# Expert-gate one-hot construction laid out token-major, with the first norm's scratch moved into the gate pool's rotating buffers

A Trainium2 kernel in Tile, reviewed for correctness before it was run.

## The reference

~~~python
import math
import jax, jax.numpy as jnp
from jax import lax
import numpy as np
D_MODEL = 1024
BATCH = 1
SEQ = 1024
DEPTH = 1
HEAD_DIM = 64
N_Q_HEADS = 8
N_KV_HEADS = 2
GROUP = N_Q_HEADS // N_KV_HEADS
ATTN_WIDTH = N_Q_HEADS * HEAD_DIM
KV_WIDTH = N_KV_HEADS * HEAD_DIM
WINDOW = 128
BLOCK = 128
ROT_DIM = HEAD_DIM // 4
ROPE_THETA = 500000.0
CONV_WIDTH = D_MODEL - ATTN_WIDTH
CONV_K = 3
PROJ_WIDTH = ATTN_WIDTH + 2 * KV_WIDTH + 3 * CONV_WIDTH
MIX_WIDTH = ATTN_WIDTH + CONV_WIDTH
N_KEYS = 128
N_EXPERTS = N_KEYS * N_KEYS
PEER_HEADS = 8
PEER_QDIM = 256
PEER_HALF = PEER_QDIM // 2
PEER_TOPK = 16
PEER_CHUNK = 128
DN_ALPHA = (2.0 * DEPTH) ** 0.25
DN_BETA = (8.0 * DEPTH) ** -0.25
LN_EPS = 1e-5
kernel_name = "hymba_swa_sink_shortconv_peer_deepnorm"
def layer_norm(x, g, b):
    xf = x.astype(jnp.float32)
    mu = jnp.mean(xf, axis=-1, keepdims=True)
    xc = xf - mu
    var = jnp.mean(xc * xc, axis=-1, keepdims=True)
    return (xc * lax.rsqrt(var + LN_EPS) * g + b).astype(x.dtype)
def rope_tables(positions, dtype):
    inv_freq = ROPE_THETA ** (-jnp.arange(0, ROT_DIM, 2, dtype=jnp.float32) / ROT_DIM)
    ang = positions.astype(jnp.float32)[..., None] * inv_freq
    return jnp.cos(ang)[:, :, None, :].astype(dtype), jnp.sin(ang)[:, :, None, :].astype(dtype)
def partial_rope(t, cos, sin):
    r1 = t[..., :ROT_DIM // 2]
    r2 = t[..., ROT_DIM // 2:ROT_DIM]
    return jnp.concatenate([r1 * cos - r2 * sin, r2 * cos + r1 * sin, t[..., ROT_DIM:]], axis=-1)
def sliding_window_attention_sinks(q, k, v, sinks):
    B, S = q.shape[0], q.shape[1]
    nb = S // BLOCK
    qb = q.reshape(B, nb, BLOCK, N_KV_HEADS, GROUP, HEAD_DIM)
    pad = ((0, 0), (BLOCK, 0), (0, 0), (0, 0))
    kp = jnp.pad(k, pad).reshape(B, nb + 1, BLOCK, N_KV_HEADS, HEAD_DIM)
    vp = jnp.pad(v, pad).reshape(B, nb + 1, BLOCK, N_KV_HEADS, HEAD_DIM)
    kc = jnp.concatenate([kp[:, :-1], kp[:, 1:]], axis=2)
    vc = jnp.concatenate([vp[:, :-1], vp[:, 1:]], axis=2)
    s = jnp.einsum('bnqhgd,bnkhd->bnhgqk', qb, kc).astype(jnp.float32) * (HEAD_DIM ** -0.5)
    qi = jnp.arange(BLOCK)[:, None]
    kj = jnp.arange(2 * BLOCK)[None, :]
    diff = qi + BLOCK - kj
    band = (diff >= 0) & (diff < WINDOW)
    key_abs = jnp.arange(nb)[:, None, None] * BLOCK + kj[None] - BLOCK
    mask = band[None] & (key_abs >= 0)
    s = jnp.where(mask[None, :, None, None], s, -jnp.inf)
    sink = sinks.astype(jnp.float32).reshape(N_KV_HEADS, GROUP)[None, None, :, :, None, None]
    m = jnp.maximum(jnp.max(s, axis=-1, keepdims=True), sink)
    p = jnp.exp(s - m)
    p = p / (jnp.sum(p, axis=-1, keepdims=True) + jnp.exp(sink - m))
    o = jnp.einsum('bnhgqk,bnkhd->bnqhgd', p.astype(v.dtype), vc)
    return o.reshape(B, S, ATTN_WIDTH)
def causal_depthwise_conv3(u, w):
    up = jnp.pad(u, ((0, 0), (CONV_K - 1, 0), (0, 0)))
    return up[:, :-2] * w[0] + up[:, 1:-1] * w[1] + up[:, 2:] * w[2]
def hybrid_mixer(h, cos, sin, w_in, b_in, attn_sinks, conv_w, w_out, b_out):
    B, S, _ = h.shape
    proj = h @ w_in + b_in
    o1 = ATTN_WIDTH
    o2 = o1 + KV_WIDTH
    o3 = o2 + KV_WIDTH
    o4 = o3 + CONV_WIDTH
    o5 = o4 + CONV_WIDTH
    q = proj[..., :o1].reshape(B, S, N_Q_HEADS, HEAD_DIM)
    k = proj[..., o1:o2].reshape(B, S, N_KV_HEADS, HEAD_DIM)
    v = proj[..., o2:o3].reshape(B, S, N_KV_HEADS, HEAD_DIM)
    gate_b = proj[..., o3:o4]
    gate_c = proj[..., o4:o5]
    xc = proj[..., o5:]
    q = partial_rope(q, cos, sin)
    k = partial_rope(k, cos, sin)
    y_attn = sliding_window_attention_sinks(q, k, v, attn_sinks)
    y_conv = gate_b * causal_depthwise_conv3(gate_c * xc, conv_w)
    y = jnp.concatenate([y_attn, y_conv], axis=-1)
    return y @ w_out + b_out
def peer_ffn(h, w_pq, sub_keys1, sub_keys2, u_experts, v_experts):
    B, S, D = h.shape
    T = B * S
    xt = h.reshape(T, D)
    q = (xt @ w_pq).reshape(T, PEER_HEADS, PEER_QDIM)
    s1 = jnp.einsum('thd,nd->thn', q[..., :PEER_HALF], sub_keys1)
    s2 = jnp.einsum('thd,nd->thn', q[..., PEER_HALF:], sub_keys2)
    v1, i1 = lax.top_k(s1, PEER_TOPK)
    v2, i2 = lax.top_k(s2, PEER_TOPK)
    cand = (v1[..., :, None] + v2[..., None, :]).reshape(T, PEER_HEADS, PEER_TOPK * PEER_TOPK)
    sc, pos = lax.top_k(cand, PEER_TOPK)
    e = (jnp.take_along_axis(i1, pos // PEER_TOPK, axis=-1) * N_KEYS
         + jnp.take_along_axis(i2, pos % PEER_TOPK, axis=-1))
    g = jax.nn.softmax(sc.astype(jnp.float32), axis=-1).astype(h.dtype)
    nc = T // PEER_CHUNK
    kk = PEER_HEADS * PEER_TOPK
    xs = xt.reshape(nc, PEER_CHUNK, D)
    es = e.reshape(nc, PEER_CHUNK, kk)
    gs = g.reshape(nc, PEER_CHUNK, kk)
    def chunk(args):
        xc, ec, gc = args
        u = jnp.take(u_experts, ec, axis=0)
        a = jax.nn.gelu(jnp.einsum('tkd,td->tk', u, xc), approximate=False)
        vv = jnp.take(v_experts, ec, axis=0)
        return jnp.einsum('tk,tkd->td', gc * a, vv)
    out = lax.map(chunk, (xs, es, gs))
    return out.reshape(B, S, D)
def setup_inputs(seed: int = 0) -> dict:
    key = jax.random.key(seed)
    ks = jax.random.split(key, 20)
    f32 = jnp.float32
    nrm = lambda k, shape, scale: jax.random.normal(k, shape, f32) * scale
    x = jax.random.normal(ks[0], (BATCH, SEQ, D_MODEL), f32)
    offs = jax.random.randint(ks[1], (BATCH, 1), 0, 1024, dtype=jnp.int32)
    positions = (jnp.arange(SEQ, dtype=jnp.int32)[None, :] + offs).astype(jnp.int32)
    return {
        "x": x,
        "positions": positions,
        "w_in": nrm(ks[2], (DEPTH, D_MODEL, PROJ_WIDTH), D_MODEL ** -0.5),
        "b_in": nrm(ks[3], (DEPTH, PROJ_WIDTH), 0.02),
        "attn_sinks": nrm(ks[4], (DEPTH, N_Q_HEADS), 0.5),
        "conv_w": nrm(ks[5], (DEPTH, CONV_K, CONV_WIDTH), CONV_K ** -0.5),
        "w_out": nrm(ks[6], (DEPTH, MIX_WIDTH, D_MODEL), MIX_WIDTH ** -0.5 * DN_BETA),
        "b_out": nrm(ks[7], (DEPTH, D_MODEL), 0.02),
        "ln1_g": 1.0 + nrm(ks[8], (DEPTH, D_MODEL), 0.02),
        "ln1_b": nrm(ks[9], (DEPTH, D_MODEL), 0.02),
        "w_pq": nrm(ks[10], (DEPTH, D_MODEL, PEER_HEADS * PEER_QDIM), D_MODEL ** -0.5),
        "sub_keys1": nrm(ks[11], (DEPTH, N_KEYS, PEER_HALF), PEER_HALF ** -0.5),
        "sub_keys2": nrm(ks[12], (DEPTH, N_KEYS, PEER_HALF), PEER_HALF ** -0.5),
        "u_experts": nrm(ks[13], (DEPTH, N_EXPERTS, D_MODEL), D_MODEL ** -0.5),
        "v_experts": nrm(ks[14], (DEPTH, N_EXPERTS, D_MODEL), (PEER_HEADS * PEER_TOPK) ** -0.5 * DN_BETA),
        "ln2_g": 1.0 + nrm(ks[15], (DEPTH, D_MODEL), 0.02),
        "ln2_b": nrm(ks[16], (DEPTH, D_MODEL), 0.02),
    }
def reference(x, positions, w_in, b_in, attn_sinks, conv_w, w_out, b_out, ln1_g, ln1_b,
              w_pq, sub_keys1, sub_keys2, u_experts, v_experts, ln2_g, ln2_b):
    cos, sin = rope_tables(positions, x.dtype)
    h = x
    for l in range(DEPTH):
        mix = hybrid_mixer(h, cos, sin, w_in[l], b_in[l], attn_sinks[l], conv_w[l], w_out[l], b_out[l])
        h = layer_norm(DN_ALPHA * h + mix, ln1_g[l], ln1_b[l])
        ff = peer_ffn(h, w_pq[l], sub_keys1[l], sub_keys2[l], u_experts[l], v_experts[l])
        h = layer_norm(DN_ALPHA * h + ff, ln2_g[l], ln2_b[l])
    return h
_drawn_inputs = setup_inputs
def setup_inputs(seed=0):
    import zlib
    import numpy as np
    out = dict(_drawn_inputs(seed))
    spreads = {}
    factors = {'b_in': 4.243,
     'attn_sinks': 8.0,
     'b_out': 3.563,
     'ln1_g': 2.957,
     'ln1_b': 2.812,
     'sub_keys1': 2.698,
     'sub_keys2': 2.703,
     'u_experts': 2.924,
     'ln2_g': 2.865,
     'ln2_b': 2.858}
    for name, (base, spread) in spreads.items():
        noise = np.random.default_rng([zlib.crc32(name.encode()), seed]).standard_normal(out[name].shape)
        drawn = base * np.exp(spread * noise) if base else spread * noise
        out[name] = __import__('jax').numpy.asarray(drawn.astype(out[name].dtype))
    for name, factor in factors.items():
        out[name] = (out[name] * factor).astype(out[name].dtype)
    return out
~~~

## The kernel before

This version passed the check below.

~~~python
import math
from contextlib import ExitStack
import numpy as np
import concourse.bacc as bacc
import concourse.bass as bass
import concourse.tile as tile
from concourse import mybir
from concourse.bass_utils import run_bass_kernel_spmd
from concourse.masks import make_identity
from concourse._compat import with_exitstack
F32 = mybir.dt.float32
F32R = mybir.dt.float32r
F16 = mybir.dt.float16
BF16 = mybir.dt.bfloat16
I32 = mybir.dt.int32
U32 = mybir.dt.uint32
AF = mybir.ActivationFunctionType
ALU = mybir.AluOpType
AX = mybir.AxisListType
PS = bass.MemoryType.PSUM
DR = bass.MemoryType.DRAM
P = 128
T = 1024
D = 1024
NJ = D // P
NB = T // P
HD = 64
NQH = 8
NH = 8
TOPK = 16
ROT = 16
ALPHA = 2.0 ** 0.25
EPS = 1e-5
NEG = -1.0e30
LOW = -3.0e38
MAGIC = 12582912.0
INV_FREQ = [float(np.float32(500000.0 ** (-i / ROT))) for i in range(0, ROT, 2)]
GROUPS = [[0, 1], [2, 3], [4, 5], [6, 7]]
DENSE = [0, 1, 2, 3, 4]
ROWS = [5, 6, 7]
D0 = DENSE[0]
ND = len(DENSE)
TD = ND * P
HALVES = [256, TD - 256] if TD > 512 else [TD]
NMAX = max(len(g) for g in GROUPS) * P
NC = 128
QUAD = 4
TG = 32
OT = 8
HB = 64
GSCALE = 2.0 ** 15
NGATHER = 4
TK = 6
ORDER = (0, 1)
AHEAD = 8
NW = 5
WIDTH = [TOPK // (a + 1) for a in range(TOPK)]
START = [sum(WIDTH[:a]) for a in range(TOPK)]
NCAND = sum(WIDTH)
def _pieces(value, bits, count):
    out = []
    for i in range(count - 1):
        m, e = math.frexp(value)
        p = math.ldexp(math.floor(m * 2 ** bits), e - bits)
        out.append(p)
        value -= p
    out.append(float(np.float32(value)))
    return out
@with_exitstack
def block_kernel(ctx: ExitStack, tc: tile.TileContext, d, out):
    nc = tc.nc
    act = nc.scalar.activation
    V = nc.vector
    G = nc.gpsimd
    const = ctx.enter_context(tc.tile_pool(name="const", bufs=1))
    dram = ctx.enter_context(tc.tile_pool(name="dram", bufs=1, space=DR))
    keep = ctx.enter_context(tc.tile_pool(name="keep", bufs=1))
    h1d = dram.tile([NB, P, D], F32, name="h1d")
    hTd = dram.tile([2, P, NJ, TD], F32, name="hTd")
    gd = dram.tile([TD // TG, P, NC, TG], F32, name="gd")
    ident = const.tile([P, P], F32, name="ident")
    make_identity(nc, ident)
    idx, gw, e12 = {}, {}, {}
    def layer_norm(o, src, par, small, sums=None):
        s = small.tile([P, 8], F32, name="lnst", bufs=2)
        junk = small.tile([P, D], F16, name="junk")
        if sums is None:
            act(junk, src, AF.Copy, accum_out=s[:, 0:1])
        else:
            V.tensor_reduce(s[:, 0:1], sums, axis=AX.X, op=ALU.add)
        V.tensor_scalar(s[:, 1:2], s[:, 0:1], -1.0 / D, None, op0=ALU.mult)
        act(junk, src, AF.Square, bias=s[:, 1:2], accum_out=s[:, 2:3])
        V.tensor_scalar(s[:, 3:4], s[:, 2:3], 1.0 / D, EPS, op0=ALU.mult, op1=ALU.add)
        act(s[:, 4:5], s[:, 3:4], AF.Sqrt)
        V.reciprocal(s[:, 5:6], s[:, 4:5])
        V.tensor_tensor(s[:, 6:7], s[:, 5:6], s[:, 5:6], op=ALU.mult)
        V.tensor_tensor(s[:, 6:7], s[:, 6:7], s[:, 3:4], op=ALU.mult)
        V.tensor_scalar(s[:, 6:7], s[:, 6:7], -0.5, 1.5, op0=ALU.mult, op1=ALU.add)
        V.tensor_tensor(s[:, 5:6], s[:, 5:6], s[:, 6:7], op=ALU.mult)
        V.scalar_tensor_tensor(o, src, s[:, 1:2], par[0], op0=ALU.add, op1=ALU.mult)
        V.scalar_tensor_tensor(o, o, s[:, 5:6], par[1], op0=ALU.mult, op1=ALU.add)
    def split(dh, dl, src, eng=nc.vector):
        act(dh, src, AF.Copy)
        eng.tensor_tensor(dl, src, dh.bitcast(F32), op=ALU.subtract)
    ln2d = d["lnp"].rearrange("(o a) e -> o a e", o=1)
    tk = ctx.enter_context(tc.tile_pool(name="tk", bufs=1))
    with ExitStack() as s1:
        p1 = s1.enter_context(tc.tile_pool(name="p1", bufs=1))
        gb = s1.enter_context(tc.tile_pool(name="gb", bufs=1))
        p2 = s1.enter_context(tc.tile_pool(name="p2", bufs=1))
        pk = s1.enter_context(tc.tile_pool(name="pk", bufs=2, space=PS))
        pm = s1.enter_context(tc.tile_pool(name="pm", bufs=2, space=PS))
        pt = s1.enter_context(tc.tile_pool(name="pt", bufs=2, space=PS))
        bias = p1.tile([P, 26], F32, name="bias")
        nc.sync.dma_start(bias, d["bias"])
        def topk16(vals, inds, src, scr, n):
            V.max(vals[:, 0:8], src)
            V.max_index(inds[:, 0:8], vals[:, 0:8], src)
            V.match_replace(scr[:, :n], vals[:, 0:8], src, LOW)
            V.max(vals[:, 8:16], scr[:, :n])
            V.max_index(inds[:, 8:16], vals[:, 8:16], scr[:, :n])
        def tree(m, o):
            V.tensor_tensor(m[:, :, 0:8], m[:, :, 0:8], m[:, :, 8:16], op=ALU.add)
            V.tensor_tensor(m[:, :, 0:4], m[:, :, 0:4], m[:, :, 4:8], op=ALU.add)
            V.tensor_tensor(m[:, :, 0:2], m[:, :, 0:2], m[:, :, 2:4], op=ALU.add)
            V.tensor_tensor(o, m[:, :, 0], m[:, :, 1], op=ALU.add)
        def gates_of_all(tb, e1, e2, g):
            f3 = gb.tile([P, 3, P], F32, name="f3")
            ei = gb.tile([P, P], I32, name="ei")
            V.tensor_copy(f3[:, 0], e1.rearrange("p h k -> p (h k)"))
            V.tensor_copy(ei, e2.rearrange("p h k -> p (h k)"))
            V.tensor_scalar(ei, ei, 7, None, op0=ALU.bitwise_and)
            V.tensor_copy(f3[:, 2], ei)
            V.tensor_tensor(f3[:, 1], e2.rearrange("p h k -> p (h k)"), f3[:, 2], op=ALU.subtract)
            tp = pk.tile([P, 4, P], F32, name="pk")
            for i in range(3):
                nc.tensor.transpose(tp[:, i], f3[:, i], ident)
            nc.tensor.transpose(tp[:, 3], g.rearrange("p h k -> p (h k)"), ident)
            iT = gb.tile([P, 5, P], F16, name="iT", bufs=2)
            act(iT[:, 0:3], tp[:, 0:3], AF.Copy)
            act(iT[:, 3], tp[:, 3], AF.Copy, scale=GSCALE)
            V.scalar_tensor_tensor(iT[:, 4], tp[:, 3], GSCALE, iT[:, 3], op0=ALU.mult, op1=ALU.subtract)
            def wide(o, i, n, step, t0):
                wshp = [P, n, HB // OT, OT]
                V.tensor_tensor(o.rearrange("p n (a t) -> p n a t", t=OT),
                                iT[:, i, t0:t0 + HB].rearrange("p (a t) -> p a t", t=OT)[:, None].to_broadcast(wshp),
                                keys[:, 0:n * step:step, None, :].to_broadcast(wshp), op=ALU.is_equal)
            shp = [P, P, OT]
            for t0 in range(0, P, TG):
                if t0 % HB == 0:
                    da = gb.tile([P, 16, HB], F16, name="da")
                    wide(da, 1, 16, 8, t0)
                    db = gb.tile([P, 3, 8, HB], F16, name="db")
                    wide(db[:, 0], 2, 8, 1, t0)
                    for i in (1, 2):
                        V.tensor_tensor(db[:, i], db[:, 0], iT[:, 2 + i, None, t0:t0 + HB].to_broadcast([P, 8, HB]),
                                        op=ALU.mult)
                st = [gb.tile([P, NC // 2, TG], F32, name="st", bufs=3) for _ in range(2)]
                for t1 in range(t0, t0 + TG, OT):
                    ts = slice(t1, t1 + OT)
                    td = slice(t1 % HB, t1 % HB + OT)
                    def mk(name):
                        return gb.tile(shp, F16, name=name, tag="hot", bufs=4)
                    o1, oh, ol = mk("o1"), mk("oh"), mk("ol")
                    V.tensor_tensor(o1, iT[:, 0, None, ts].to_broadcast(shp), keys, op=ALU.is_equal)
                    for o, i in ((oh, 1), (ol, 2)):
                        V.tensor_tensor(o.rearrange("p (a b) t -> p a b t", b=8),
                                        da[:, :, None, td].to_broadcast([P, 16, 8, OT]),
                                        db[:, i, None, :, td].to_broadcast([P, 16, 8, OT]), op=ALU.mult)
                    for t2 in range(0, OT, 4):
                        ps = pk.tile([P, 4, P], F32, name="pk")
                        for t in range(4):
                            nc.tensor.matmul(ps[:, t], oh[:, :, t2 + t], o1[:, :, t2 + t], start=True, stop=False)
                            nc.tensor.matmul(ps[:, t], ol[:, :, t2 + t], o1[:, :, t2 + t], start=False, stop=True)
                        tt = t1 - t0 + t2
                        for z in range(2):
                            act(st[z][:, :, tt:tt + 4].rearrange("p n t -> p t n"),
                                ps[:, :, z * 64:(z + 1) * 64], AF.Copy, scale=1.0 / GSCALE)
                    yield
                for z in range(2):
                    nc.sync.dma_start(gd[((tb - D0) * P + t0) // TG, :, z * 64:(z + 1) * 64], st[z])
        def product_keys(tb, v16, i16):
            cand = tk.tile([P, NH, NCAND], F32, name="cand")
            for a in range(8):
                w = WIDTH[a]
                V.tensor_tensor(cand[:, :, START[a]:START[a] + w], v16[:, 1, :, 0:w],
                                v16[:, 0, :, a:a + 1].to_broadcast([P, NH, w]), op=ALU.add)
            V.tensor_tensor(cand[:, :, START[8]:], v16[:, 0, :, 8:16],
                            v16[:, 1, :, 0:1].to_broadcast([P, NH, 8]), op=ALU.add)
            sc = tk.tile([P, NH, TOPK], F32, name="sc")
            pi = tk.tile([P, NH, TOPK], U32, name="pi")
            scr = tk.tile([P, P], F32, name="scr2", bufs=2)
            for h in range(NH):
                topk16(sc[:, h], pi[:, h], cand[:, h], scr, NCAND)
                if h % 2:
                    yield
            g = (keep if tb in ROWS else tk).tile([P, NH, TOPK], F32, name=f"g{tb}" if tb in ROWS else "g")
            V.tensor_tensor(g, sc, sc[:, :, 0:1].to_broadcast([P, NH, TOPK]), op=ALU.subtract)
            act(g, g, AF.Exp)
            gs = tk.tile([P, NH], F32, name="gs")
            V.tensor_reduce(gs, g, axis=AX.X, op=ALU.add)
            V.reciprocal(gs, gs)
            V.tensor_tensor(g, g, gs[:, :, None].to_broadcast([P, NH, TOPK]), op=ALU.mult)
            pf = tk.tile([P, NH, TOPK], F16, name="pf")
            V.tensor_copy(pf, pi)
            fi = tk.tile([P, 2, NH, TOPK], F16, name="fi")
            V.tensor_copy(fi, i16)
            df = tk.tile([P, 2, NH, TOPK], F16, name="df")
            V.tensor_copy(df[:, :, :, 0:1], fi[:, :, :, 0:1])
            V.tensor_tensor(df[:, :, :, 1:], fi[:, :, :, 1:], fi[:, :, :, :-1], op=ALU.subtract)
            e1 = tk.tile([P, NH, TOPK], F16, name="e1")
            e2 = tk.tile([P, NH, TOPK], F16, name="e2")
            HH = NH // 2
            for q in range(2):
                hs = slice(q * HH, (q + 1) * HH)
                shp = [P, HH, TOPK, TOPK]
                def mk(name):
                    return tk.tile(shp, F16, name=name, tag="dec", bufs=4)
                x1, x2 = mk("x1"), mk("x2")
                act(x1, df[:, 0, hs, :, None].to_broadcast(shp), AF.Copy)
                act(x2, df[:, 1, hs, :, None].to_broadcast(shp), AF.Copy)
                ge = mk("ge")
                V.tensor_tensor(ge, pf[:, hs, None, :].to_broadcast(shp), thr[:, None].to_broadcast(shp), op=ALU.is_ge)
                V.tensor_tensor(x1, x1, ge, op=ALU.mult)
                tree(x1, e1[:, hs])
                yield
                V.tensor_tensor(ge, ge, dst[:, None].to_broadcast(shp), op=ALU.mult)
                b = tk.tile([P, HH, TOPK], F16, name="b")
                tree(ge, b)
                V.tensor_tensor(b, pf[:, hs], b, op=ALU.subtract)
                yield
                g2 = mk("g2")
                V.tensor_tensor(g2, b[:, :, None, :].to_broadcast(shp), rnk[:, None].to_broadcast(shp), op=ALU.is_ge)
                V.tensor_tensor(x2, x2, g2, op=ALU.mult)
                tree(x2, e2[:, hs])
                yield
            e12[tb] = (e1, e2)
            gw[tb] = g
            if tb in ROWS:
                ef = tk.tile([P, NH, TOPK], F32, name="ef")
                V.scalar_tensor_tensor(ef, e1, 128.0, e2, op0=ALU.mult, op1=ALU.add)
                ix = keep.tile([P, NH * TOPK], I32, name=f"ix{tb}")
                V.tensor_copy(ix, ef.rearrange("p h k -> p (h k)"))
                idx[tb] = ix
            else:
                yield from gates_of_all(tb, e1, e2, g)
        NM = NMAX
        kT = p1.tile([P, 2, P + NM], F32, name="kT")
        utail = p1.tile([P, 4, 2], F32, name="utail")
        V.memset(utail, 0.0)
        vprev = None
        best = {}
        side = iter(())
        loads = []
        def weights(c):
            raw = p2.tile([P, NJ, P], F32, name="raw", tag="raw", bufs=4)
            loads.append(nc.sync.dma_start(raw, d["wall"][c]))
            wh = p2.tile([P, NJ, P], F32R, name="wh", bufs=2)
            wl = p2.tile([P, NJ, P], F32R, name="wl", bufs=2)
            split(wh, wl, raw, G)
            return wh, wl
        def project(c, mov, n, w=None):
            wh, wl = w or weights(c)
            ps = pm.tile([P, 512], F32, name="mm")
            mh, ml = mov
            for j in range(NJ):
                for i, (w, m) in enumerate(((wh, mh), (wh, ml), (wl, mh))):
                    nc.tensor.matmul(ps[:, :n], w[:, j], m[:, j, :n], start=(j == 0 and i == 0),
                                     stop=(j == NJ - 1 and i == 2))
            next(side, None)
            if c % 3:
                next(side, None)
            return ps
        def spans(gi):
            blocks = GROUPS[gi]
            return blocks, len(blocks), len(blocks) * P, blocks[0] * P
        def rows_in(gi):
            blocks, nb, n, t0 = spans(gi)
            first = weights(0)
            xh = p2.tile([P, NJ, NM], F32R, name="xh", tag="T", bufs=4)
            xl = p2.tile([P, NJ, NM], F32R, name="xl", tag="T", bufs=4)
            for j in range(0, NJ, 2):
                raw = p2.tile([P, 2, NM], F32, name="rawx", tag="raw", bufs=4)
                nc.sync.dma_start(raw[:, :, :n], d["xT"][:, j:j + 2, t0:t0 + n])
                split(xh[:, j:j + 2, :n], xl[:, j:j + 2, :n], raw[:, :, :n])
            qkv = p1.tile([P, nb, 768], F32, name="qkv", tag="qkv")
            for c in range(6):
                ps = project(c, (xh, xl), n, None if c else first)
                cT = p2.tile([P, NM], F32, name="cT", bufs=2)
                act(cT[:, :n], ps[:, :n], AF.Identity, bias=bias[:, c:c + 1])
                tp = pt.tile([P, 4, P], F32, name="tp")
                for b in range(nb):
                    nc.tensor.transpose(tp[:, b], cT[:, b * P:(b + 1) * P], ident)
                act(qkv[:, :, c * P:(c + 1) * P], tp[:, :nb], AF.Copy)
            return xh, xl, qkv
        def scores(gi, b, qkv):
            tb = GROUPS[gi][b]
            if b == 0 and gi:
                last = P * len(GROUPS[gi - 1])
                V.tensor_copy(kT[:, :, 0:P], kT[:, :, last:last + P])
            qk = qkv[:, b, 0:640].rearrange("p (h e) -> p h e", e=HD)
            ra = p1.tile([P, 10, ROT], F32, name="ra", bufs=2)
            rb = p1.tile([P, 10, ROT], F32, name="rb", bufs=2)
            V.tensor_tensor(ra, qk[:, :, 0:ROT], cs[:, tb:tb + 1].to_broadcast([P, 10, ROT]), op=ALU.mult)
            V.tensor_tensor(rb, qk[:, :, 0:ROT], sn[:, tb:tb + 1].to_broadcast([P, 10, ROT]), op=ALU.mult)
            V.tensor_tensor(qk[:, :, 0:8], ra[:, :, 0:8], rb[:, :, 8:16], op=ALU.subtract)
            V.tensor_tensor(qk[:, :, 8:16], ra[:, :, 8:16], rb[:, :, 0:8], op=ALU.add)
            kd = p1.tile([P, 2, 2, HD], F32, name="kd", bufs=2)
            V.tensor_copy(kd, qk[:, 8:10, None].to_broadcast([P, 2, 2, HD]))
            vn = p1.tile([P, P], F32, name="vn", bufs=3)
            V.tensor_copy(vn, qkv[:, b, 640:768])
            tp = pt.tile([P, 4, P], F32, name="tp")
            for c in range(4):
                nc.tensor.transpose(tp[:, c], qkv[:, b, c * P:(c + 1) * P], ident)
            qT = p1.tile([P, 4, P], F32, name="qT")
            act(qT, tp, AF.Copy, scale=HD ** -0.5)
            tp = pt.tile([P, 4, P], F32, name="tp")
            for c in range(2):
                nc.tensor.transpose(tp[:, c], kd[:, c].rearrange("p a e -> p (a e)"), ident)
            act(kT[:, :, (b + 1) * P:(b + 2) * P], tp[:, 0:2], AF.Copy)
            first = tb == 0
            k0 = P if first else 0
            nk = 2 * P - k0
            nm = p1.tile([P, NQH], F32, name="nm", bufs=2)
            den = p1.tile([P, NQH], F32, name="den", bufs=2)
            S = []
            for hp in range(2):
                s = p1.tile([P, 4, nk], F32, name="S", tag="t4k", bufs=TK)
                sp = [pm.tile([P, 2, 256], F32, name=f"sp{z}", tag="sp", bufs=2) for z in range(2)]
                for z in range(2):
                    nc.tensor.matmul(sp[z][:, :, :nk], identb, maskb[:, None, k0:].to_broadcast([P, 2, nk]),
                                     start=True, stop=False)
                for hh in range(2):
                    pr = 2 * hp + hh
                    for z in range(2):
                        zs = slice(z * HD, (z + 1) * HD)
                        nc.tensor.matmul(sp[z][:, hh, :nk], qT[zs, pr], kT[zs, pr // 2, b * P + k0:(b + 2) * P],
                                         start=False, stop=(hh == 1))
                h0 = 4 * hp
                for z in range(2):
                    V.tensor_reduce(nm[:, h0 + z:h0 + 4:2], sp[z][:, :, :nk], axis=AX.X, op=ALU.max, negate=True)
                V.tensor_tensor(nm[:, h0:h0 + 4], nm[:, h0:h0 + 4], nsinks[:, h0:h0 + 4], op=ALU.min)
                for z in range(2):
                    for hh in range(2):
                        h4 = 2 * hh + z
                        act(s[:, h4], sp[z][:, hh, :nk], AF.Exp, bias=nm[:, h0 + h4:h0 + h4 + 1],
                            accum_out=den[:, h0 + h4:h0 + h4 + 1])
                S.append(s)
            se = p1.tile([P, NQH], F32, name="se", bufs=2)
            V.tensor_tensor(se, sinks, nm, op=ALU.add)
            act(se, se, AF.Exp)
            V.tensor_tensor(den, den, se, op=ALU.add)
            V.reciprocal(den, den)
            return S, den, vn, k0, nk
        def values(b, y, S, den, vn, k0, nk):
            nonlocal vprev
            yh, yl = y
            po = pm.tile([P, NQH, HD], F32, name="po", tag="sp", bufs=2)
            for hp in range(2):
                pT = p1.tile([P, 4, nk], F32, name="pT", tag="t4k", bufs=TK)
                for hh in range(2):
                    tp = pt.tile([P, 2, nk], F32, name="tp")
                    for z in range(2):
                        for kk in range(0, nk, P):
                            nc.tensor.transpose(tp[:, z, kk:kk + P], S[hp][:, 2 * hh + z, kk:kk + P], ident)
                    act(pT[:, 2 * hh:2 * hh + 2], tp, AF.Copy)
                for h4 in range(4):
                    h = 4 * hp + h4
                    vs = slice((h // 4) * HD, (h // 4 + 1) * HD)
                    for kk in range(0, nk, P):
                        vt = vn if kk == nk - P else vprev
                        nc.tensor.matmul(po[:, h], pT[:, h4, kk:kk + P], vt[:, vs],
                                         start=(kk == 0), stop=(kk == nk - P))
            vprev = vn
            ya = p1.tile([P, NQH, HD], F32, name="ya")
            V.tensor_tensor(ya, po, den[:, :, None].to_broadcast([P, NQH, HD]), op=ALU.mult)
            tp = pt.tile([P, 4, P], F32, name="tp")
            for c in range(4):
                nc.tensor.transpose(tp[:, c], ya[:, 2 * c:2 * c + 2].rearrange("p a e -> p (a e)"), ident)
            split(yh[:, 0:4, b * P:(b + 1) * P], yl[:, 0:4, b * P:(b + 1) * P], tp)
        def conv(gi, c, x, y):
            blocks, nb, n, t0 = spans(gi)
            xh, xl = x
            yh, yl = y
            pc = project(10 + c, (xh, xl), n)
            gc = p2.tile([P, NM], F32, name="cT", bufs=2)
            act(gc[:, :n], pc[:, :n], AF.Identity, bias=bias[:, 10 + c:11 + c])
            px = project(14 + c, (xh, xl), n)
            u = p1.tile([P, NM + 2], F32, name="u")
            V.tensor_copy(u[:, 0:2], utail[:, c])
            V.scalar_tensor_tensor(u[:, 2:n + 2], px[:, :n], bias[:, 14 + c:15 + c], gc[:, :n],
                                   op0=ALU.add, op1=ALU.mult)
            V.tensor_copy(utail[:, c], u[:, n:n + 2])
            cv = p1.tile([P, NM], F32, name="cv")
            act(cv[:, :n], u[:, 0:n], AF.Copy, scale=convw[:, c, 0:1])
            for t in (1, 2):
                V.scalar_tensor_tensor(cv[:, :n], u[:, t:t + n], convw[:, c, t:t + 1], cv[:, :n],
                                       op0=ALU.mult, op1=ALU.add)
            pg = project(6 + c, (xh, xl), n)
            V.scalar_tensor_tensor(cv[:, :n], pg[:, :n], bias[:, 6 + c:7 + c], cv[:, :n],
                                   op0=ALU.add, op1=ALU.mult)
            split(yh[:, 4 + c, :n], yl[:, 4 + c, :n], cv[:, :n])
        def mixed(gi, y):
            blocks, nb, n, t0 = spans(gi)
            yh, yl = y
            r = p1.tile([P, nb, D], F32, name="r", tag="r")
            rsum = p1.tile([P, nb, 8], F32, name="rsum", bufs=2)
            with tc.issue_after(loads[-1].ins):
                nc.sync.dma_start(r, d["x"][t0:t0 + n].rearrange("(b p) e -> p b e", p=P))
            for c in range(8):
                ps = project(18 + c, (yh, yl), n)
                mT = p2.tile([P, NM], F32, name="cT", bufs=2)
                act(mT[:, :n], ps[:, :n], AF.Identity, bias=bias[:, 18 + c:19 + c])
                tp = pt.tile([P, 4, P], F32, name="tp")
                for b in range(nb):
                    nc.tensor.transpose(tp[:, b], mT[:, b * P:(b + 1) * P], ident)
                for b in range(nb):
                    rc = r[:, b, c * P:(c + 1) * P]
                    V.scalar_tensor_tensor(rc, rc, ALPHA, tp[:, b], op0=ALU.mult, op1=ALU.add,
                                           accum_out=rsum[:, b, c:c + 1])
            return r, rsum
        def normed(gi, r, rsum):
            blocks, nb, n, t0 = spans(gi)
            hh_ = p2.tile([P, NJ, NM], F32R, name="hh", tag="T", bufs=4)
            hl_ = p2.tile([P, NJ, NM], F32R, name="hl", tag="T", bufs=4)
            for b, tb in enumerate(blocks):
                layer_norm(r[:, b], r[:, b], (ln1[:, 0], ln1[:, 1]), p1, rsum[:, b])
                nc.sync.dma_start(h1d[tb], r[:, b])
                for q in range(2):
                    tp = pt.tile([P, 4, P], F32, name="tp")
                    for j in range(4):
                        nc.tensor.transpose(tp[:, j], r[:, b, (4 * q + j) * P:(4 * q + j + 1) * P], ident)
                    split(hh_[:, 4 * q:4 * q + 4, b * P:(b + 1) * P], hl_[:, 4 * q:4 * q + 4, b * P:(b + 1) * P], tp)
            lo, hi = [f(t for t in blocks if t in DENSE) if any(t in DENSE for t in blocks) else None
                      for f in (min, max)]
            if lo is not None:
                dsl = slice((lo - D0) * P, (hi + 1 - D0) * P)
                ssl = slice((lo - blocks[0]) * P, (hi + 1 - blocks[0]) * P)
                nc.sync.dma_start(hTd[0, :, :, dsl], hh_[:, :, ssl].bitcast(F32))
                nc.sync.dma_start(hTd[1, :, :, dsl], hl_[:, :, ssl].bitcast(F32))
            return hh_, hl_
        def keys_of(gi, h):
            blocks, nb, n, t0 = spans(gi)
            hh_, hl_ = h
            v16 = [tk.tile([P, 2, NH, TOPK], F32, name="v16", bufs=4) for b in range(nb)]
            i16 = [tk.tile([P, 2, NH, TOPK], U32, name="i16", bufs=4) for b in range(nb)]
            for c in range(16):
                ps = project(26 + c, (hh_, hl_), n)
                qq = p2.tile([P, NM], F32, name="cT", bufs=2)
                act(qq[:, :n], ps[:, :n], AF.Copy)
                sp = pt.tile([P, 4, P], F32, name="tp")
                for b in range(nb):
                    nc.tensor.matmul(sp[:, b], qq[:, b * P:(b + 1) * P], skT[:, c % 2], start=True, stop=True)
                for b in range(nb):
                    scr = tk.tile([P, P], F32, name="scr", bufs=2)
                    topk16(v16[b][:, c % 2, c // 2], i16[b][:, c % 2, c // 2], sp[:, b], scr, P)
            for b, tb in enumerate(blocks):
                best[tb] = (v16[b], i16[b])
        def chosen(gi):
            for tb in sorted(GROUPS[gi], key=lambda t: t in ROWS):
                yield from product_keys(tb, *best[tb])
        xin = rows_in(0)
        skT = const.tile([P, 2, P], F32, name="skT")
        nc.sync.dma_start(skT, d["skT"].rearrange("s p n -> p s n"))
        mask = p1.tile([P, 2 * P], F32, name="mask")
        G.memset(mask, 0.0)
        G.affine_select(out=mask, in_=mask, pattern=[[1, 2 * P]], compare_op=ALU.is_gt, fill=NEG,
                        base=0, channel_multiplier=-1)
        G.affine_select(out=mask, in_=mask, pattern=[[-1, 2 * P]], compare_op=ALU.is_ge, fill=NEG,
                        base=P, channel_multiplier=1)
        maskb = p1.tile([P, 2 * P], BF16, name="maskb")
        G.tensor_copy(maskb, mask)
        identb = p1.tile([P, P], BF16, name="identb")
        G.tensor_copy(identb, ident)
        convw = p1.tile([P, 4, 3], F32, name="convw")
        nc.sync.dma_start(convw, d["convw"])
        sinks = p1.tile([P, NQH], F32, name="sinks")
        nc.sync.dma_start(sinks, d["sinks"].to_broadcast([P, NQH]))
        nsinks = p1.tile([P, NQH], F32, name="nsinks")
        V.tensor_scalar(nsinks, sinks, -1.0, None, op0=ALU.mult)
        ln1 = p1.tile([P, 2, D], F32, name="ln1")
        nc.gpsimd.dma_start(ln1, d["lnp"].rearrange("(o a) e -> o a e", o=1)[:, 0:2].to_broadcast([P, 2, D]))
        thr = tk.tile([P, TOPK, TOPK], F16, name="thr")
        dst = tk.tile([P, TOPK, TOPK], F16, name="dst")
        rnk = tk.tile([P, TOPK, TOPK], F16, name="rnk")
        for r in range(TOPK):
            G.memset(thr[:, r], float(START[r]) if r else -1.0)
            G.memset(dst[:, r], float(START[r] - START[r - 1]) if r else 0.0)
            G.memset(rnk[:, r], float(r) if r else -1.0)
        keys = gb.tile([P, P, OT], F16, name="keys")
        G.iota(keys, pattern=[[1, P], [0, OT]], base=0, channel_multiplier=0,
               allow_small_or_imprecise_dtypes=True)
        cs = p1.tile([P, NB, ROT], F32, name="cs")
        sn = p1.tile([P, NB, ROT], F32, name="sn")
        posi = p1.tile([P, NB], I32, name="posi")
        nc.sync.dma_start(posi, d["pos"])
        posf = p1.tile([P, NB], F32, name="posf")
        V.tensor_copy(posf, posi)
        ang = p1.tile([P, NB, 8], F32, name="ang")
        for i, f in enumerate(INV_FREQ):
            V.tensor_scalar(ang[:, :, i], posf, f, None, op0=ALU.mult)
        n = p1.tile([P, NB, 8], F32, name="n")
        for scale, bits, count in ((4096.0, 7, 4), (1.0, 11, 3)):
            full = 2.0 * math.pi * scale
            V.tensor_scalar(n, ang, float(np.float32(1.0 / full)), MAGIC, op0=ALU.mult, op1=ALU.add)
            V.tensor_scalar(n, n, MAGIC, None, op0=ALU.subtract)
            for c in _pieces(full, bits, count):
                V.scalar_tensor_tensor(ang, n, -c, ang, op0=ALU.mult, op1=ALU.add)
        lim = float(np.nextafter(np.float32(math.pi), np.float32(0)))
        V.tensor_scalar(ang, ang, lim, -lim, op0=ALU.min, op1=ALU.max)
        act(sn[:, :, 0:8], ang, AF.Sin)
        V.tensor_scalar(n, ang, float(np.float32(math.pi / 2)), float(np.float32(2 * math.pi)),
                        op0=ALU.is_gt, op1=ALU.mult)
        V.tensor_scalar(ang, ang, float(np.float32(math.pi / 2)), None, op0=ALU.add)
        V.tensor_tensor(ang, ang, n, op=ALU.subtract)
        V.tensor_scalar(ang, ang, lim, -lim, op0=ALU.min, op1=ALU.max)
        act(cs[:, :, 0:8], ang, AF.Sin)
        V.tensor_copy(sn[:, :, 8:16], sn[:, :, 0:8])
        V.tensor_copy(cs[:, :, 8:16], cs[:, :, 0:8])
        for gi, blocks in enumerate(GROUPS):
            xh, xl, qkv = xin
            y = [p2.tile([P, NJ, NM], F32R, name=f"y{z}", tag="T", bufs=4) for z in range(2)]
            a = scores(gi, 0, qkv)
            conv(gi, 0, (xh, xl), y)
            b = scores(gi, 1, qkv)
            conv(gi, 1, (xh, xl), y)
            values(0, y, *a)
            conv(gi, 2, (xh, xl), y)
            values(1, y, *b)
            conv(gi, 3, (xh, xl), y)
            r, rsum = mixed(gi, y)
            if gi + 1 < len(GROUPS):
                xin = rows_in(gi + 1)
            h = normed(gi, r, rsum)
            keys_of(gi, h)
            for _ in side:
                pass
            side = chosen(gi)
    with ExitStack() as s2:
        gp = s2.enter_context(tc.tile_pool(name="gp", bufs=1, reuse_waits="tile"))
        pd = s2.enter_context(tc.tile_pool(name="pd", bufs=6, space=PS, reuse_waits="tile"))
        pg = s2.enter_context(tc.tile_pool(name="pg", bufs=1, space=PS, reuse_waits="tile"))
        dh = s2.enter_context(tc.tile_pool(name="dh", bufs=1, reuse_waits="tile"))
        dn = s2.enter_context(tc.tile_pool(name="dn", bufs=1, reuse_waits="tile"))
        lens = HALVES
        offs = [sum(lens[:i]) for i in range(len(lens))]
        hT = [dh.tile([P, NJ, TD], F32R, name=f"hT{z}") for z in range(2)]
        for j in range(NJ):
            for z in range(2):
                with tc.issue_after(loads[j - NJ].ins), tc.high_priority():
                    nc.sync.dma_start(hT[z][:, j].bitcast(F32), hTd[z, :, j])
        accT = None
        def second_norm(tb, src):
            par = []
            for i in (2, 3):
                p = gp.tile([P, D], F32, name="ln2", tag="t4k", bufs=NGATHER)
                G.dma_start(p, ln2d[:, i:i + 1].to_broadcast([P, 1, D]).rearrange("p a e -> p (a e)"))
                par.append(p)
            o = gp.tile([P, D], F32, name="o", tag="t4k", bufs=NGATHER)
            layer_norm(o, src, par, gp)
            G.dma_start(out[tb * P:(tb + 1) * P], o)
        W = {}
        gq = {}
        def up(c):
            q = c // QUAD
            raw = dn.tile([P, NJ, P], F32, name="uraw", tag="raw", bufs=4)
            nc.sync.dma_start(raw, d["uT"][c])
            uh = dn.tile([P, NJ, P], F32R, name="uh", tag="uh", bufs=2)
            ul = dn.tile([P, NJ, P], F32R, name="ul", tag="ul", bufs=2)
            split(uh, ul, raw)
            ps = [pd.tile([P, 512], F32, name="pd") for _ in lens]
            for j in range(NJ):
                for k, (w, z) in enumerate(((uh, 0), (uh, 1), (ul, 0))):
                    for i, n in enumerate(lens):
                        nc.tensor.matmul(ps[i][:, :n], w[:, j], hT[z][:, j, offs[i]:offs[i] + n], start=(j == 0 and k == 0),
                                         stop=(j == NJ - 1 and k == 2))
            if q not in gq:
                gq[q] = dn.tile([P, TD // TG, QUAD, TG], F32, name="gq", bufs=2)
                nc.sync.dma_start(gq[q], gd[:, :, q * QUAD:(q + 1) * QUAD].rearrange("a p c t -> p a c t"))
            ge = dn.tile([P, TD], F32, name="ge", bufs=2)
            for i, n in enumerate(lens):
                act(ge[:, offs[i]:offs[i] + n], ps[i][:, :n], AF.Gelu)
            V.tensor_tensor(ge.rearrange("p (a t) -> p a t", t=TG), ge.rearrange("p (a t) -> p a t", t=TG),
                            gq[q][:, :, c % QUAD], op=ALU.mult)
            wh = dn.tile([P, TD], F32R, name="Wh", bufs=NW)
            wl = dn.tile([P, TD], F32R, name="Wl", bufs=NW)
            split(wh, wl, ge)
            W[c] = (wh, wl)
        def values_of(q, jj, tags=("vh", "vl")):
            raw = dn.tile([P, 2, QUAD, P], F32, name="vraw", tag="raw", bufs=4)
            nc.sync.dma_start(raw, d["vL"][q, jj])
            vh = dn.tile([P, 2, QUAD, P], F32R, name="vh", tag=tags[0], bufs=2)
            vl = dn.tile([P, 2, QUAD, P], F32R, name="vl", tag=tags[1], bufs=2)
            split(vh, vl, raw, G)
            return vh, vl
        def add(q, j, v, halves):
            nonlocal accT
            if accT is None:
                accT = dn.tile([P, NJ, TD], F32, name="accT")
            vh, vl = v
            ps = {i: pd.tile([P, 512], F32, name="pd") for i in halves}
            for k in range(QUAD):
                wh, wl = W[q * QUAD + k]
                for p, (vv, w) in enumerate(((vh, wh), (vh, wl), (vl, wh))):
                    for i in halves:
                        n = lens[i]
                        nc.tensor.matmul(ps[i][:, :n], vv[:, j % 2, k], w[:, offs[i]:offs[i] + n],
                                         start=(k == 0 and p == 0), stop=(k == QUAD - 1 and p == 2))
            for i in halves:
                n = lens[i]
                o = accT[:, j, offs[i]:offs[i] + n]
                if q == 0:
                    act(o, ps[i][:, :n], AF.Copy)
                else:
                    V.tensor_tensor(o, o, ps[i][:, :n], op=ALU.add)
        def down(q, jj):
            v = values_of(q, jj)
            for j in (2 * jj, 2 * jj + 1):
                add(q, j, v, range(len(lens)))
        def finish(b):
            h1 = dn.tile([P, D], F32, name="h1f", tag="raw", bufs=4)
            nc.sync.dma_start(h1, h1d[DENSE[b]])
            sums = gp.tile([P, 2], F32, name="sums", bufs=2)
            for z in range(2):
                tp = pd.tile([P, 4, P], F32, name="pd")
                for j in range(4):
                    nc.tensor.transpose(tp[:, j], accT[:, 4 * z + j, b * P:(b + 1) * P], ident)
                hz = h1[:, z * 512:(z + 1) * 512]
                V.scalar_tensor_tensor(hz, hz, ALPHA, tp.rearrange("p a e -> p (a e)"), op0=ALU.mult, op1=ALU.add,
                                       accum_out=sums[:, z:z + 1])
            layer_norm(h1, h1, par, gp, sums)
            nc.sync.dma_start(out[DENSE[b] * P:(DENSE[b] + 1) * P], h1)
        def gathered(tb):
            g = gw[tb].rearrange("p h k -> p (h k)")
            h1 = gp.tile([P, D], F32, name="h1", tag="t4k", bufs=NGATHER)
            G.dma_start(h1, h1d[tb])
            h1p = pg.tile([P, D], F32, name="pg")
            act(h1p, h1, AF.Copy)
            a = gp.tile([P, P], F32, name="a", bufs=2)
            for k in range(P):
                row = gp.tile([P, D], F32, name="row", tag="t4k", bufs=NGATHER)
                G.indirect_dma_start(out=row, out_offset=None, in_=d["u"],
                                     in_offset=bass.IndirectOffsetOnAxis(ap=idx[tb][:, k:k + 1], axis=0))
                V.scalar_tensor_tensor(row, row, 1.0, h1p, op0=ALU.mult, op1=ALU.mult, accum_out=a[:, k:k + 1])
                yield
            act(a, a, AF.Gelu)
            V.tensor_tensor(a, a, g, op=ALU.mult)
            acc = pg.tile([P, D], F32, name="pg")
            h1 = gp.tile([P, D], F32, name="h1", tag="t4k", bufs=NGATHER)
            G.dma_start(h1, h1d[tb])
            act(acc, h1, AF.Copy, scale=ALPHA)
            for k in range(P):
                row = gp.tile([P, D], F32, name="row", tag="t4k", bufs=NGATHER)
                G.indirect_dma_start(out=row, out_offset=None, in_=d["v"],
                                     in_offset=bass.IndirectOffsetOnAxis(ap=idx[tb][:, k:k + 1], axis=0))
                V.scalar_tensor_tensor(acc, row, a[:, k:k + 1], acc, op0=ALU.mult, op1=ALU.add)
                yield
            second_norm(tb, acc)
        def all_gathered():
            for tb in ROWS:
                yield from gathered(tb)
        steps = all_gathered()
        total = 2 * P * len(ROWS)
        units = NC + NC // QUAD * 4
        done = 0
        def advance(u):
            nonlocal done
            while done < min(total, AHEAD + (total - AHEAD) * u * 10 // (9 * units)):
                next(steps, None)
                done += 1
        unit = 0
        last = NC // QUAD - 1
        for q in range(last + 1):
            seq = [(up, q * QUAD)]
            if q:
                seq += [(down, q - 1, jj) for jj in range(4)]
            seq += [(up, q * QUAD + i) for i in range(1, QUAD)]
            for f, *args in seq:
                f(*args)
                next(side, None)
                unit += 1
                advance(unit)
        vs = [values_of(last, jj, ("vh", "vl") if jj < 2 else ("uh", "ul")) for jj in range(4)]
        for _ in steps:
            pass
        par = []
        for i in (2, 3):
            p = gp.tile([P, D], F32, name="ln2", tag="t4k", bufs=NGATHER)
            nc.sync.dma_start(p, ln2d[:, i:i + 1].to_broadcast([P, 1, D]).rearrange("p a e -> p (a e)"))
            par.append(p)
        for i in ORDER:
            for j in range(NJ):
                add(last, j, vs[j // 2], [i])
            for b in range(offs[i] // P, (offs[i] + lens[i]) // P):
                finish(b)
def lay_out(i):
    def m(name):
        return np.asarray(i[name])
    f = np.ascontiguousarray
    x = m("x")[0]
    w = np.concatenate([m("w_in")[0], m("w_out")[0], m("w_pq")[0]], axis=1)
    nch = w.shape[1] // P
    return {
        "x": f(x),
        "xT": f(x.T.reshape(NJ, P, T).transpose(1, 0, 2)),
        "pos": f(m("positions")[0].reshape(NB, P).T),
        "wall": f(w.reshape(NJ, P, nch, P).transpose(2, 1, 0, 3)),
        "bias": f(np.concatenate([m("b_in")[0], m("b_out")[0]]).reshape(26, P).T),
        "sinks": f(m("attn_sinks")),
        "convw": f(m("conv_w")[0].reshape(3, 4, P).transpose(2, 1, 0)),
        "lnp": f(np.stack([m("ln1_g")[0], m("ln1_b")[0], m("ln2_g")[0], m("ln2_b")[0]])),
        "skT": f(np.stack([m("sub_keys1")[0].T, m("sub_keys2")[0].T])),
        "u": f(m("u_experts")[0]),
        "v": f(m("v_experts")[0]),
        "uT": f(m("u_experts")[0].reshape(NC, P, NJ, P).transpose(0, 3, 2, 1)),
        "vL": f(m("v_experts")[0].reshape(NC // QUAD, QUAD, P, NJ // 2, 2, P).transpose(0, 3, 2, 4, 1, 5)),
    }
def kernel(**inputs):
    nc = bacc.Bacc("TRN2", target_bir_lowering=False, num_devices=1)
    arrays = {f"in_{k}": a for k, a in lay_out(inputs).items()}
    d = {k[3:]: nc.dram_tensor(k, a.shape, mybir.dt.from_np(a.dtype), kind="ExternalInput").ap()
         for k, a in arrays.items()}
    out = nc.dram_tensor("out_0_dram", (T, D), F32, kind="ExternalOutput").ap()
    with tile.TileContext(nc, schedule_with_timeline_sim=True) as tc:
        block_kernel(tc, d, out)
    r = run_bass_kernel_spmd(nc, [arrays], core_ids=[0])
    return r.results[0]["out_0_dram"].reshape(1, T, D)
~~~

## The change

The change builds the first-index one-hot `o1` token-major, so each matmul streams a contiguous 128-column moving operand instead of one strided by eight elements. ScalarE writes a copy of the transposed indices repeated eight times (`i1w`), and VectorE compares it with a small key row over unit-step innermost runs. To make room for the new 2 KiB tile, the first layer norm's throwaway output leaves its own buffer and borrows a slot of the `hot` ring.

~~~diff
--- before.py
+++ after.py
@@ -80,11 +80,11 @@
     gd = dram.tile([TD // TG, P, NC, TG], F32, name="gd")
     ident = const.tile([P, P], F32, name="ident")
     make_identity(nc, ident)
     idx, gw, e12 = {}, {}, {}
-    def layer_norm(o, src, par, small, sums=None):
+    def layer_norm(o, src, par, small, sums=None, spare=None):
         s = small.tile([P, 8], F32, name="lnst", bufs=2)
-        junk = small.tile([P, D], F16, name="junk")
+        junk = spare() if spare else small.tile([P, D], F16, name="junk")
         if sums is None:
             act(junk, src, AF.Copy, accum_out=s[:, 0:1])
         else:
             V.tensor_reduce(s[:, 0:1], sums, axis=AX.X, op=ALU.add)
@@ -139,14 +139,17 @@
             iT = gb.tile([P, 5, P], F16, name="iT", bufs=2)
             act(iT[:, 0:3], tp[:, 0:3], AF.Copy)
             act(iT[:, 3], tp[:, 3], AF.Copy, scale=GSCALE)
             V.scalar_tensor_tensor(iT[:, 4], tp[:, 3], GSCALE, iT[:, 3], op0=ALU.mult, op1=ALU.subtract)
+            i1w = gb.tile([P, P, OT], F16, name="i1w")
+            act(i1w, tp[:, 0, :, None].to_broadcast([P, P, OT]), AF.Copy)
             def wide(o, i, n, step, t0):
                 wshp = [P, n, HB // OT, OT]
                 V.tensor_tensor(o.rearrange("p n (a t) -> p n a t", t=OT),
                                 iT[:, i, t0:t0 + HB].rearrange("p (a t) -> p a t", t=OT)[:, None].to_broadcast(wshp),
                                 keys[:, 0:n * step:step, None, :].to_broadcast(wshp), op=ALU.is_equal)
             shp = [P, P, OT]
+            shr = [P, OT, P // OT, OT]
             for t0 in range(0, P, TG):
                 if t0 % HB == 0:
                     da = gb.tile([P, 16, HB], F16, name="da")
                     wide(da, 1, 16, 8, t0)
@@ -160,19 +163,23 @@
                     ts = slice(t1, t1 + OT)
                     td = slice(t1 % HB, t1 % HB + OT)
                     def mk(name):
                         return gb.tile(shp, F16, name=name, tag="hot", bufs=4)
-                    o1, oh, ol = mk("o1"), mk("oh"), mk("ol")
-                    V.tensor_tensor(o1, iT[:, 0, None, ts].to_broadcast(shp), keys, op=ALU.is_equal)
+                    o1 = gb.tile([P, OT, P], F16, name="o1", tag="hot", bufs=4)
+                    oh, ol = mk("oh"), mk("ol")
+                    V.tensor_tensor(o1.rearrange("p t (a b) -> p t a b", b=OT),
+                                    i1w[:, ts, None, :].to_broadcast(shr),
+                                    row.rearrange("p (a b) -> p a b", b=OT)[:, None].to_broadcast(shr),
+                                    op=ALU.is_equal)
                     for o, i in ((oh, 1), (ol, 2)):
                         V.tensor_tensor(o.rearrange("p (a b) t -> p a b t", b=8),
                                         da[:, :, None, td].to_broadcast([P, 16, 8, OT]),
                                         db[:, i, None, :, td].to_broadcast([P, 16, 8, OT]), op=ALU.mult)
                     for t2 in range(0, OT, 4):
                         ps = pk.tile([P, 4, P], F32, name="pk")
                         for t in range(4):
-                            nc.tensor.matmul(ps[:, t], oh[:, :, t2 + t], o1[:, :, t2 + t], start=True, stop=False)
-                            nc.tensor.matmul(ps[:, t], ol[:, :, t2 + t], o1[:, :, t2 + t], start=False, stop=True)
+                            nc.tensor.matmul(ps[:, t], oh[:, :, t2 + t], o1[:, t2 + t], start=True, stop=False)
+                            nc.tensor.matmul(ps[:, t], ol[:, :, t2 + t], o1[:, t2 + t], start=False, stop=True)
                         tt = t1 - t0 + t2
                         for z in range(2):
                             act(st[z][:, :, tt:tt + 4].rearrange("p n t -> p t n"),
                                 ps[:, :, z * 64:(z + 1) * 64], AF.Copy, scale=1.0 / GSCALE)
@@ -423,9 +430,10 @@
             blocks, nb, n, t0 = spans(gi)
             hh_ = p2.tile([P, NJ, NM], F32R, name="hh", tag="T", bufs=4)
             hl_ = p2.tile([P, NJ, NM], F32R, name="hl", tag="T", bufs=4)
             for b, tb in enumerate(blocks):
-                layer_norm(r[:, b], r[:, b], (ln1[:, 0], ln1[:, 1]), p1, rsum[:, b])
+                layer_norm(r[:, b], r[:, b], (ln1[:, 0], ln1[:, 1]), p1, rsum[:, b],
+                           lambda: gb.tile([P, D], F16, name="junk", tag="hot", bufs=4))
                 nc.sync.dma_start(h1d[tb], r[:, b])
                 for q in range(2):
                     tp = pt.tile([P, 4, P], F32, name="tp")
                     for j in range(4):
@@ -489,8 +497,10 @@
             G.memset(rnk[:, r], float(r) if r else -1.0)
         keys = gb.tile([P, P, OT], F16, name="keys")
         G.iota(keys, pattern=[[1, P], [0, OT]], base=0, channel_multiplier=0,
                allow_small_or_imprecise_dtypes=True)
+        row = gb.tile([P, P], F16, name="keyrow")
+        G.iota(row, pattern=[[1, P]], base=0, channel_multiplier=0, allow_small_or_imprecise_dtypes=True)
         cs = p1.tile([P, NB, ROT], F32, name="cs")
         sn = p1.tile([P, NB, ROT], F32, name="sn")
         posi = p1.tile([P, NB], I32, name="posi")
         nc.sync.dma_start(posi, d["pos"])
~~~

## The check

The check is the build for the chip, then a run in the instruction-level simulator with its race detector on. The run must end, and the outputs must be finite and agree with the reference within bounds. The ways it can end:

A. it passes
B. a data race: two accesses to the same memory (SBUF, PSUM or DRAM) that nothing orders, a PSUM bank conflict among them
C. a semaphore race: a wait that different increments can meet, or an increment or clear that is not ordered with a wait and can change what the wait sees
D. deadlock or hang: instructions wait on each other for ever, whether the build finds the cycle, the simulator stops, or the run times out
E. NaN or inf turns up in an output or on the way
F. wrong values: finite, but they differ from the reference by more than the check allows
G. a read of memory that was never written or still holds another tile's data, or an access out of bounds
H. the build refuses the kernel: no space, an operand or instruction that the hardware rules do not allow, or a check of the builder such as low-precision accumulation
I. the chip stops the program with an error

## The review, before the run

**SBUF space (least trusted).** All stage-one pools are open together. Bytes per partition after the change:
- `const` 1536, `keep` 3072, `tk` 25568.
- `p1` 66496, which is 68544 less the 2048 of `junk`.
- `gb` 46848, which is 44544 plus 2048 for `i1w` and 256 for `keyrow`.
- `p2` 67584.

The sum is 211104, against 210848 before. The Trainium skill's SBUF page gives about 208 KiB usable, or 212992. Rounding every small tile to 32 bytes adds under 100. Rounding to 128 bytes brings the total to about 212864. The net growth is only 256 bytes, but this margin is the thinnest in the change.

**`hot` ring, four slots.** The junk tile is `[P, D]` F16, 2048 bytes, the same size as `o1`, `oh` and `ol`. Each `t1` trip writes three hot tiles and finishes their matmuls before `yield`. `normed` calls no `project`, so the generator cannot advance inside it. Each junk tile therefore falls between whole trips, and no live hot tile spans it. Junk has one writer, `act(junk, src, AF.Square, ...)`, because `sums` is given, and it has no reader. Every release depends only on earlier code, so first writes in code order cannot form a cycle.

**`i1w`, one slot.** It is written once per dense block and read through that block's four `t0` loops across yields. The next block's write comes after the previous generator body ends, because `chosen` runs blocks in sequence. The slot wait points backward only.

**Lifetime past stage one.** `side` still runs in the second stage, but group 3 is `[6, 7]`, both in `ROWS`. It never enters `gates_of_all`, so `gb` is not touched after closing. Block 4's gates are drained by `for _ in side` in group 3. Second-stage norms pass no `spare` and use `gp`.

**Names.** `row` in the outer scope is a closure variable for `gates_of_all`. `gathered` assigns its own local `row`. Nothing else in the outer scope rebinds it, and it is set before the first `chosen`.

**Indices.** `tp[:, 0, :, None].to_broadcast([P, P, OT])` gives `i1w[k, t, b] = e1[t, k]`. The slice `i1w[:, ts, None, :]` has shape [P, 8, 1, 8] and broadcasts to `shr` = [P, 8, 16, 8]. The key row viewed as [P, 1, 16, 8] holds `n = 8a + b`. So `o1[k, t, n] = (e1[t, k] == n)`, and `o1[:, t2 + t]` equals the old `o1[:, :, t2 + t]`. Here `ts` is absolute in the 128 tokens and `td` stays relative to the 64-token half, as each tile requires.

**Operand shapes.** Three free dimensions on `tensor_tensor` are already used by the `oh`/`ol` products. Zero-step ScalarE inputs already appear for `x1`. The new ScalarE read is 1024 elements, below the Trainium skill's 4K PSUM limit, and stays inside one bank.

**PSUM.** `tp` gains one ScalarE reader next to an existing VectorE reader. Tracked same-bank accesses order the two, and `ps` cannot take that slot before all readers finish. The start/stop pairs per 128-column group are unchanged, and each group closes before the next opens.

**Numerics.** Indices and keys run 0 to 127 and are exact in F16. Gate splitting and scaling are untouched. The norm's sum comes from `accum_out`, not from junk.

**Initialisation.** `row` is filled by an `iota` over all 128 columns with `channel_multiplier=0`. `i1w` and `o1` are fully written before use.

**Memory reuse by the second stage.** The `p1`/`gb` boundary moves by 2 KiB. `hT` lies about 20 to 61 KB above `tk`, still inside `p1`. All `p1` tiles finish in `normed`, before the last weight loads that the `hT` DMAs follow.

Chances: A 88%, B 1%, C 1%, D 2%, E 1%, F 2%, G 1%, H 4%, I 0%.
Forecast: A

## The result

The version passed the check. It also gave the right result on a Trainium2 chip.

## An earlier try

An earlier version of this change was refused by the build:

~~~text
ValueError: Not enough space for pool "p2" with 66 kb per partition, max_allocated=0 in MemoryType.SB. There was 65.625 kb per partition left
  Pool allocated at kernel.py:110
  line 734, in kernel: block_kernel(tc, d, out)
~~~

From that version to this one:

~~~diff
--- before.py
+++ after.py
@@ -81,9 +81,9 @@
     ident = const.tile([P, P], F32, name="ident")
     make_identity(nc, ident)
     idx, gw, e12 = {}, {}, {}
-    def layer_norm(o, src, par, small, sums=None):
+    def layer_norm(o, src, par, small, sums=None, spare=None):
         s = small.tile([P, 8], F32, name="lnst", bufs=2)
-        junk = small.tile([P, D], F16, name="junk")
+        junk = spare() if spare else small.tile([P, D], F16, name="junk")
         if sums is None:
             act(junk, src, AF.Copy, accum_out=s[:, 0:1])
         else:
@@ -431,7 +431,8 @@
             hh_ = p2.tile([P, NJ, NM], F32R, name="hh", tag="T", bufs=4)
             hl_ = p2.tile([P, NJ, NM], F32R, name="hl", tag="T", bufs=4)
             for b, tb in enumerate(blocks):
-                layer_norm(r[:, b], r[:, b], (ln1[:, 0], ln1[:, 1]), p1, rsum[:, b])
+                layer_norm(r[:, b], r[:, b], (ln1[:, 0], ln1[:, 1]), p1, rsum[:, b],
+                           lambda: gb.tile([P, D], F16, name="junk", tag="hot", bufs=4))
                 nc.sync.dma_start(h1d[tb], r[:, b])
                 for q in range(2):
                     tp = pt.tile([P, 4, P], F32, name="tp")
~~~

## Which parts matter

Each of these was run through the same check:

- the change without its part at lines 164 to 165 (from `o1, oh, ol = mk("o1"), mk("oh"), mk("ol")`) of the kernel before: was refused by the build ("AssertionError: matmul output free dimension mismatch: expected 8 (rhs free dimension), but got 128 /   line 273, in project: next(side, None) /   line 465, in chosen: yield from product_keys(tb, *best[tb])")
- the change without its part at lines 173 to 174 (from `nc.tensor.matmul(ps[:, t], oh[:, :, t2 + t], o1[:, :, t2 + t], start=T`) of the kernel before: was refused by the build ("AssertionError: matmul output free dimension mismatch: expected 8 (rhs free dimension), but got 128 /   line 277, in project: next(side, None) /   line 469, in chosen: yield from product_keys(tb, *best[tb])")

## Why

**Space decided the earlier try.** That try kept `junk = small.tile([P, D], F16, name="junk")` in `p1` while `gb` already held the new tiles. The build then asked 66 kb for `p2` and found 65.625, which is 0.375 kb short.

`junk` is 1024 F16 elements, 2 KiB per partition. The step from that try to this version touches only where `junk` lives: `spare` takes it from the `hot` ring, whose four slots already exist. By arithmetic `p2` now finds 67.625 kb and leaves 1.625. That slack was not printed.

**The borrowed slot.** `o1`, `oh`, `ol` and `junk` are each 2048 bytes, so the ring does not grow. With `sums` given, `junk` has one writer, `act(junk, src, AF.Square, bias=s[:, 1:2], accum_out=s[:, 2:3])`, and no reader.

`normed` calls no `project`, so the generator cannot advance inside it. Each `t1` trip writes its three hot tiles and all their matmuls before its `yield`. The junk tile therefore falls between whole trips. In code order the holders of its slot and their readers come before it, so its wait points backward. A `yield` between writing `o1` and its matmuls would let `junk` into the ring while hot tiles were live, weakening this argument (not run).

**Layout and its reader.** `o1` is now `[P, OT, P]`, and the matmul streams `o1[:, t2 + t]`, 128 columns. The two left-out parts show that these belong together. Old writer with new index, or new writer with old index, gives an 8-column moving operand. The build refused both: "expected 8 (rhs free dimension), but got 128".

**Which token, which key.** `i1w[:, ts, None, :]` spreads one token's index, stored eight times, over 16 groups of eight. `row.rearrange("p (a b) -> p a b", b=OT)` puts key `8a + b` at that place, so `o1[:, t]` is one where the index equals the key.

`ts` runs over 128 tokens, as `i1w` does; `td` is taken modulo `HB` for `da` and `db`. Using `td` on `i1w` would be right for tokens 0 to 63. At `t1 = 64` it would read token 0's entries, giving finite wrong gates with no shape error (not run). Indices and keys are at most 127, exact in F16.

**Lifetime of `i1w`.** It has one slot, and its readers span several yields. `chosen` runs blocks in sequence with `yield from`, so the next dense block's write follows the previous block's last read in code. Blocks 6 and 7 are in `ROWS` and never enter `gates_of_all`, so the part of `side` that runs in the second stage leaves `gb` alone.

**PSUM.** The write of `i1w` adds a ScalarE read of `tp`, and the next write to that slot waits for it. Start and stop flags are unchanged: each 128-column group closes before the next opens.

**What the evidence leaves open.** No run left out `i1w` or the `keyrow` tile, and the wide compare was left out only together with the new shape of `o1`. No timing is shown, so whether the unit-stride operands were faster is unknown. The refusal implies 224 bytes more ahead of `p2` than the tile sizes add up to, if 208 KiB is usable. What accounts for them is not shown.

## On a chip

This version also gave the right result on a Trainium2 chip, so the values are not left to the simulator alone. Neither result shows a speed gain from the contiguous operands; the Trainium skill's SBUF page says that crossing 16-byte lines costs bandwidth, but no timing is shown.

## The review in hindsight

The forecast was right. The deciding step was adding up all stage-one pools with "2048 of `junk`" taken out of `p1`, finding a net growth of only 256 bytes, and calling that margin the thinnest. The earlier try bears this out: with `junk` still in `p1`, the same sum is 213152 against about 208 KiB (about 212,800), over the limit.

The reasoning on the `hot` ring was also the part that mattered. It checked the size, the single writer, and that `normed` cannot advance the generator.

One allowance did not cover the whole overhead, though the review's two roundings bracket it. "Rounding every small tile to 32 bytes adds under 100" is right as a sum, but it was the smaller allowance. Taking 212992 usable bytes and the printed 65.625 kb, 145792 bytes were gone ahead of `p2`, while the review's tile sizes plus `junk` give 145568. The overhead is thus 224 bytes on that capacity. The alternative of rounding to 128 bytes, said to reach "about 212864", would leave about nothing; the message implies about 1664 left. Neither changes the verdict.

## What to carry to other kernels

When a change adds a tile to a nearly full SBUF, add up every pool open at the same time: here 0.375 kb too much was a refusal, and the pool named in the message was the last of stage one's SBUF pools to be opened, not the one that grew. Before a write-only scratch tile borrows a slot of an existing ring, check that its size fits the slot, that nothing reads it, and that its write falls between complete uses of that ring. When a tile's axes are swapped, change the writer and every indexed reader together; an index left on the wrong axis was caught by the build's shape check here because the two axis lengths differ.
